# Hand-over of split weight panels between the scalar, vector and tensor engines in half-panel steps, with the semaphore counts and the down-projection loop adapted

A Trainium2 kernel in raw Bass, reviewed for correctness before it was run.

## The reference

~~~python
import jax, jax.numpy as jnp
from jax import lax
import numpy as np
D_MODEL = 2048
BATCH = 1
SEQ = 256
DEPTH = 1
N_META = 16
GLA_HEADS = 4
GLA_KDIM = D_MODEL // 2
GLA_VDIM = D_MODEL
GLA_DK = GLA_KDIM // GLA_HEADS
GLA_DV = GLA_VDIM // GLA_HEADS
GLA_GATE_RANK = 16
GLA_GATE_TAU = 16.0
GLA_CHUNK = 64
MLA_HEADS = D_MODEL // 128
MLA_Q_LORA = D_MODEL // 4
MLA_KV_LORA = D_MODEL // 4
MLA_NOPE = 128
MLA_ROPE = 64
MLA_QK = MLA_NOPE + MLA_ROPE
MLA_V = 128
ROPE_THETA = 10000.0
Q_BLOCK = 128
FF_HIDDEN = -(-(8 * D_MODEL) // (3 * 256)) * 256
EPS = 1e-6
IN_SPLITS = (GLA_KDIM, GLA_KDIM, GLA_VDIM, GLA_VDIM, GLA_GATE_RANK,
             MLA_Q_LORA, MLA_KV_LORA, MLA_ROPE, D_MODEL, D_MODEL)
N_IN = sum(IN_SPLITS)
kernel_name = "hybrid_gla_mla_gated_block"
def rmsnorm(x, g):
    xf = x.astype(jnp.float32)
    y = xf * lax.rsqrt(jnp.mean(xf * xf, axis=-1, keepdims=True) + EPS)
    return (y * g.astype(jnp.float32)).astype(x.dtype)
def rope_tables(length):
    inv = 1.0 / (ROPE_THETA ** (jnp.arange(0, MLA_ROPE, 2, dtype=jnp.float32) / MLA_ROPE))
    ang = jnp.arange(length, dtype=jnp.float32)[:, None] * inv[None, :]
    return jnp.cos(ang), jnp.sin(ang)
def apply_rope(x, cos, sin):
    xf = x.astype(jnp.float32)
    x1, x2 = jnp.split(xf, 2, axis=-1)
    return jnp.concatenate([x1 * cos - x2 * sin, x2 * cos + x1 * sin], axis=-1).astype(x.dtype)
def split_heads(t, n, d):
    b, l, _ = t.shape
    return t.reshape(b, l, n, d).transpose(0, 2, 1, 3)
def gla_chunk(state, xs):
    q, k, v, g = xs
    c = q.shape[2]
    b = jnp.cumsum(g, axis=2)
    qd = q * jnp.exp(b)
    causal = jnp.tril(jnp.ones((c, c), dtype=bool))
    a = jnp.einsum('bhtd,bhsd->bhts', qd, k * jnp.exp(-b))
    a = jnp.where(causal, a, 0.0)
    o = jnp.einsum('bhts,bhsv->bhtv', a, v) + jnp.einsum('bhtd,bhdv->bhtv', qd, state)
    b_last = b[:, :, -1, :]
    new_state = (jnp.exp(b_last)[..., None] * state
                 + jnp.einsum('bhsd,bhsv->bhdv', k * jnp.exp(b_last[:, :, None, :] - b), v))
    return new_state, o
def gla_scan(q, k, v, g):
    bsz, h, length, _ = q.shape
    n_real = length - N_META
    s0 = jnp.zeros((bsz, h, GLA_DK, GLA_DV), jnp.float32)
    s_meta, o_meta = gla_chunk(s0, (q[:, :, :N_META], k[:, :, :N_META],
                                    v[:, :, :N_META], g[:, :, :N_META]))
    n_chunks = n_real // GLA_CHUNK
    def to_chunks(t):
        return jnp.moveaxis(t[:, :, N_META:].reshape(bsz, h, n_chunks, GLA_CHUNK, t.shape[-1]), 2, 0)
    _, o_real = lax.scan(gla_chunk, s_meta, (to_chunks(q), to_chunks(k), to_chunks(v), to_chunks(g)))
    o_real = jnp.moveaxis(o_real, 0, 2).reshape(bsz, h, n_real, GLA_DV)
    return jnp.concatenate([o_meta, o_real], axis=2)
def gla_branch(zq, zk, zv, zr, zlr, gate_w2, gate_b, onorm_g):
    bsz, length, _ = zq.shape
    q = split_heads(zq, GLA_HEADS, GLA_DK).astype(jnp.float32) * (GLA_DK ** -0.5)
    k = split_heads(zk, GLA_HEADS, GLA_DK).astype(jnp.float32)
    v = split_heads(zv, GLA_HEADS, GLA_DV).astype(jnp.float32)
    logit = (zlr @ gate_w2 + gate_b).astype(jnp.float32)
    g = split_heads(jax.nn.log_sigmoid(logit) / GLA_GATE_TAU, GLA_HEADS, GLA_DK)
    o = gla_scan(q, k, v, g).transpose(0, 2, 1, 3)
    o = rmsnorm(o, onorm_g)
    r = zr.reshape(bsz, length, GLA_HEADS, GLA_DV).astype(jnp.float32)
    return (o * jax.nn.silu(r)).astype(zr.dtype).reshape(bsz, length, GLA_VDIM)
def causal_block_attention(q, k, v):
    bsz, h, length, dqk = q.shape
    scale = dqk ** -0.5
    s_m = jnp.einsum('bhqd,bhkd->bhqk', q[:, :, :N_META], k[:, :, :N_META]).astype(jnp.float32) * scale
    s_m = jnp.where(jnp.tril(jnp.ones((N_META, N_META), dtype=bool)), s_m, -1e30)
    o_meta = jnp.einsum('bhqk,bhkd->bhqd', jax.nn.softmax(s_m, axis=-1).astype(v.dtype), v[:, :, :N_META])
    n_real = length - N_META
    n_blocks = n_real // Q_BLOCK
    q_blocks = jnp.moveaxis(q[:, :, N_META:].reshape(bsz, h, n_blocks, Q_BLOCK, dqk), 2, 0)
    key_pos = jnp.arange(length)
    def one_block(args):
        qb, i = args
        q_pos = N_META + i * Q_BLOCK + jnp.arange(Q_BLOCK)
        s = jnp.einsum('bhqd,bhkd->bhqk', qb, k).astype(jnp.float32) * scale
        s = jnp.where(key_pos[None, :] <= q_pos[:, None], s, -1e30)
        p = jax.nn.softmax(s, axis=-1).astype(v.dtype)
        return jnp.einsum('bhqk,bhkd->bhqd', p, v)
    o_real = lax.map(one_block, (q_blocks, jnp.arange(n_blocks)))
    o_real = jnp.moveaxis(o_real, 0, 2).reshape(bsz, h, n_real, v.shape[-1])
    return jnp.concatenate([o_meta, o_real], axis=2)
def mla_branch(zcq, zckv, zkr, q_a_norm_g, w_uq, kv_a_norm_g, w_ukv, q_norm_g, k_norm_g, cos, sin):
    bsz, length, _ = zcq.shape
    q = (rmsnorm(zcq, q_a_norm_g) @ w_uq).reshape(bsz, length, MLA_HEADS, MLA_QK)
    kv = (rmsnorm(zckv, kv_a_norm_g) @ w_ukv).reshape(bsz, length, MLA_HEADS, MLA_NOPE + MLA_V)
    k_nope, v = kv[..., :MLA_NOPE], kv[..., MLA_NOPE:]
    k_rope = jnp.broadcast_to(zkr[:, :, None, :], (bsz, length, MLA_HEADS, MLA_ROPE))
    k = jnp.concatenate([k_nope, k_rope], axis=-1)
    q = rmsnorm(q, q_norm_g)
    k = rmsnorm(k, k_norm_g)
    cs, sn = cos[:, None, :], sin[:, None, :]
    q = jnp.concatenate([q[..., :MLA_NOPE], apply_rope(q[..., MLA_NOPE:], cs, sn)], axis=-1)
    k = jnp.concatenate([k[..., :MLA_NOPE], apply_rope(k[..., MLA_NOPE:], cs, sn)], axis=-1)
    o = causal_block_attention(q.transpose(0, 2, 1, 3), k.transpose(0, 2, 1, 3), v.transpose(0, 2, 1, 3))
    return o.transpose(0, 2, 1, 3).reshape(bsz, length, MLA_HEADS * MLA_V)
def setup_inputs(seed: int = 0) -> dict:
    key = jax.random.key(seed)
    ks = jax.random.split(key, 20)
    f32 = jnp.float32
    def nrm(k, shape, fan_in):
        return jax.random.normal(k, shape, f32) * (fan_in ** -0.5)
    def gain(k, shape):
        return 1.0 + 0.02 * jax.random.normal(k, shape, f32)
    return {
        "x": jax.random.normal(ks[0], (BATCH, SEQ, D_MODEL), f32),
        "meta_tokens": jax.random.normal(ks[1], (N_META, D_MODEL), f32),
        "norm1_g": gain(ks[2], (DEPTH, D_MODEL)),
        "w_in": nrm(ks[3], (DEPTH, D_MODEL, N_IN), D_MODEL),
        "gla_gate_w2": nrm(ks[4], (DEPTH, GLA_GATE_RANK, GLA_KDIM), GLA_GATE_RANK),
        "gla_gate_b": 0.1 * jax.random.normal(ks[5], (DEPTH, GLA_KDIM), f32),
        "gla_onorm_g": gain(ks[6], (DEPTH, GLA_DV)),
        "w_branch_a": nrm(ks[7], (DEPTH, GLA_VDIM, D_MODEL), GLA_VDIM),
        "q_a_norm_g": gain(ks[8], (DEPTH, MLA_Q_LORA)),
        "w_uq": nrm(ks[9], (DEPTH, MLA_Q_LORA, MLA_HEADS * MLA_QK), MLA_Q_LORA),
        "kv_a_norm_g": gain(ks[10], (DEPTH, MLA_KV_LORA)),
        "w_ukv": nrm(ks[11], (DEPTH, MLA_KV_LORA, MLA_HEADS * (MLA_NOPE + MLA_V)), MLA_KV_LORA),
        "q_norm_g": gain(ks[12], (DEPTH, MLA_QK)),
        "k_norm_g": gain(ks[13], (DEPTH, MLA_QK)),
        "w_branch_b": nrm(ks[14], (DEPTH, MLA_HEADS * MLA_V, D_MODEL), MLA_HEADS * MLA_V),
        "w_out": nrm(ks[15], (DEPTH, D_MODEL, D_MODEL), D_MODEL),
        "norm2_g": gain(ks[16], (DEPTH, D_MODEL)),
        "w_gate_up": nrm(ks[17], (DEPTH, D_MODEL, 2 * FF_HIDDEN), D_MODEL),
        "w_down": nrm(ks[18], (DEPTH, FF_HIDDEN, D_MODEL), FF_HIDDEN),
    }
def reference(x, meta_tokens, norm1_g, w_in, gla_gate_w2, gla_gate_b, gla_onorm_g, w_branch_a,
              q_a_norm_g, w_uq, kv_a_norm_g, w_ukv, q_norm_g, k_norm_g, w_branch_b, w_out,
              norm2_g, w_gate_up, w_down):
    bsz, seq, d = x.shape
    meta = jnp.broadcast_to(meta_tokens[None].astype(x.dtype), (bsz, N_META, d))
    h_res = jnp.concatenate([meta, x], axis=1)
    cos, sin = rope_tables(h_res.shape[1])
    split_idx = np.cumsum(IN_SPLITS)[:-1].tolist()
    for l in range(DEPTH):
        h = rmsnorm(h_res, norm1_g[l])
        z = h @ w_in[l]
        zq, zk, zv, zr, zlr, zcq, zckv, zkr, za, zb = jnp.split(z, split_idx, axis=-1)
        y_a = gla_branch(zq, zk, zv, zr, zlr, gla_gate_w2[l], gla_gate_b[l], gla_onorm_g[l]) @ w_branch_a[l]
        y_b = mla_branch(zcq, zckv, zkr, q_a_norm_g[l], w_uq[l], kv_a_norm_g[l], w_ukv[l],
                         q_norm_g[l], k_norm_g[l], cos, sin) @ w_branch_b[l]
        merged = jax.nn.sigmoid(za) * y_a + jax.nn.sigmoid(zb) * y_b
        h_res = h_res + merged @ w_out[l]
        h2 = rmsnorm(h_res, norm2_g[l])
        gu = h2 @ w_gate_up[l]
        g, u = gu[..., :FF_HIDDEN], gu[..., FF_HIDDEN:]
        h_res = h_res + (jax.nn.silu(g) * u) @ w_down[l]
    return h_res[:, N_META:]
_drawn_inputs = setup_inputs
def setup_inputs(seed=0):
    import zlib
    import numpy as np
    out = dict(_drawn_inputs(seed))
    spreads = {}
    factors = {'norm1_g': 3.769,
     'gla_gate_b': 3.622,
     'gla_onorm_g': 7.954,
     'q_a_norm_g': 8.0,
     'kv_a_norm_g': 8.0,
     'q_norm_g': 8.0,
     'k_norm_g': 8.0,
     'norm2_g': 13.071}
    for name, (base, spread) in spreads.items():
        noise = np.random.default_rng([zlib.crc32(name.encode()), seed]).standard_normal(out[name].shape)
        drawn = base * np.exp(spread * noise) if base else spread * noise
        out[name] = __import__('jax').numpy.asarray(drawn.astype(out[name].dtype))
    for name, factor in factors.items():
        out[name] = (out[name] * factor).astype(out[name].dtype)
    return out
~~~

## The kernel before

This version passed the check below.

Parts that the change does not touch are left out, as marked.

~~~python
from contextlib import ExitStack
import numpy as np
import concourse.bass as bass
from concourse import mybir
F32 = mybir.dt.float32
F32R = mybir.dt.float32r
I32 = mybir.dt.int32
ACT = mybir.ActivationFunctionType
ALU = mybir.AluOpType
P = 128
D = 2048
META = 16
SEQ = 256
L = META + SEQ
KT = D // P
EPS = 1e-6
GLA_HEADS, DK, DV, RANK, TAU, CHUNK = 4, 256, 512, 16, 16.0, 64
HEADS, LORA, NOPE, ROPE, DVM = 16, 512, 128, 64, 128
QK = NOPE + ROPE
LT = LORA // P
FF = 5632
FT = FF // P
NEG = -1e30
LN_EXP = "natural_log_exp_and_others"
C_Q, C_K, C_V, C_R = 0, 1024, 2048, 4096
C_LR = 6144
C_CQ = C_LR + RANK
C_CKV = C_CQ + LORA
C_KR = C_CKV + LORA
C_ZA = C_KR + ROPE
C_ZB = C_ZA + D
PANEL = 2048
RAW, SPL = 4, 2
PAIRS = HEADS // 2
P_LAT = 1
P_MLA, N_MLA = P_LAT + 8, 4
P_GLA, N_GLA = P_MLA + N_MLA * PAIRS, 12
P_MRG, N_MRG = P_GLA + N_GLA * GLA_HEADS, 12
P_OUT, N_OUT = P_MRG + N_MRG * 4, 4
P_FF, N_FF = P_OUT + N_OUT * 4, 4
P_DN, N_DN = P_FF + N_FF * (FF // 256), 4
PANELS = P_DN + N_DN * (FT // 4)
G_1, G_2, G_O, G_QA, G_KVA, G_QN, G_QR, G_KN, G_KR, G_B, G_ALL = 0, 16, 32, 36, 40, 44, 45, 46, 47, 48, 56
TOK = ((0, META), (META, META + P), (META + P, L))
# ... lines 45 to 48 left out
class Chain:
    def __init__(self, eng, sem):
        self.eng, self.sem, self.total, self.base, self.k = eng, sem, 0, 0, 0
    def link(self, ins):
        self.k += 1
        ins.then_inc(self.sem, 1)
        self.eng.wait_ge(self.sem, self.base + self.k)
    def enter(self, turn, per):
        self.close()
        self.base, self.per = turn * per + self.total, per
# ... lines 59 to 65 left out
def build(nc, x, meta, w_in, w2, w_a, w_uq, w_ukv, w_b, w_out, w_gu, w_dn, gains, consts, out):
    ctx = ExitStack()
    with ctx:
        def sem(name):
            return ctx.enter_context(nc.semaphore(name))
        BASE = 16512
        top = [0]
        def put(name, shape, dt=F32, at=None):
            size = -(-4 * int(np.prod(shape[1:])) // 32) * 32
            if at is None:
# ... lines 76 to 204 left out
        psum = ctx.enter_context(nc.psum_tensor("psum", [P, 8, 512], F32))
        def pair(b, n):
            return psum[:, b:b + 2, 0:n]
        raw_in = [sem(f"raw_in{s}") for s in range(RAW)]
        hi_done = sem("hi_done")
        lo_done = sem("lo_done")
        used = sem("used")
        act_own, dve_own, pool_own = sem("act_own"), sem("dve_own"), sem("pool_own")
        block = ctx.enter_context(nc.Block())
        def after(p0, per, i, j):
            return i * per + (p0 + j + 1)
        def raw_value(p0, per, i, j):
            p = p0 + j
            return i * (16 * per // RAW) + 16 * (p // RAW + 1)
        def slot(p0, j, n):
            return (p0 + j) % n
        UQ_PARTS = ((0, NOPE, 0), (NOPE, QK, LT * 2 * NOPE))
        def uq_part(t, a, b, at, from_raw):
            if from_raw:
                return t[:, 0:LT * 2 * QK].rearrange("p (k h c) -> p k h c", k=LT, h=2)[:, :, :, a:b]
            return t[:, at:at + LT * 2 * (b - a)].rearrange("p (k h c) -> p k h c", k=LT, h=2)
        S = {}
        def s(name):
            if name not in S:
                S[name] = sem(name)
            return S[name]
        FREE = {"pe": ("norm_sums", "o_added", "p_turned"),
                "act": ("sr_out", "o_out", "ro_done", "sg_done"),
                "dve": ("x2_out0", "x2_out1", "af_done", "gated", "merged", "a_lo_done")}
        def free_at_start(eng, owner):
            for name in FREE[owner]:
                eng.sem_inc(s(name), 1)
        @block.sync
        def _(sp):
            def load(p0, per, i, j, dst, src):
                if p0 + j >= RAW:
                    sp.wait_ge(lo_done, after(p0, per, i, j) - RAW)
                sp.dma_start(dst, src).then_inc(raw_in[slot(p0, j, RAW)], 16)
            def wide(p0, per, i, j, w, row0, col0):
                dst = raw[slot(p0, j, RAW)][:, :].rearrange("p (k c) -> p k c", k=8)
                src = w[row0:row0 + 8 * P, :].rearrange("(k p) c -> p k c", p=P)[:, :, bass.ds(col0, 256)]
                load(p0, per, i, j, dst, src)
            sp.dma_start(ident[:, :], consts["ident"]).then_inc(s("ident_in"), 16)
            sp.dma_start(xm[:, :], meta).then_inc(s("xm_in"), 16)
            xv = x.rearrange("o (t p) d -> p (o t) d", p=P)
            for f in range(4):
                sp.dma_start(xn[:, :, f * 512:(f + 1) * 512], xv[:, :, f * 512:(f + 1) * 512]).then_inc(s(f"xn_in{f}"), 16)
            sp.dma_start(gain[:, :], gains).then_inc(s("gain_in"), 16)
            small = raw[0][:, 0:KT * (RANK + ROPE)].rearrange("p (k c) -> p k c", k=KT)
            wk = w_in.rearrange("(k p) c -> p k c", p=P)
            sp.dma_start(small[:, :, 0:RANK], wk[:, :, C_LR:C_LR + RANK]).then_inc(s("lr_in"), 16)
            sp.dma_start(small[:, :, RANK:], wk[:, :, C_KR:C_KR + ROPE]).then_inc(raw_in[0], 16)
            for j in range(3):
                wide(P_LAT, 8, 0, j, w_in, (j % 2) * 8 * P, C_CQ + 256 * (j // 2))
            for t, name in ((rot2, "rot2"), (halves, "halves"), (dup, "dup"), (causal, "causal"), (cos2, "cos2"), (sin2, "sin2"),
                            (inchunk, "inchunk"), (keep, "keep")):
                sp.dma_start(t[:], consts[name]).then_inc(s(f"const_{name}"), 16)
            for j in range(3, 8):
                wide(P_LAT, 8, 0, j, w_in, (j % 2) * 8 * P, C_CQ + 256 * (j // 2))
# ... lines 264 to 273 left out
            with sp.Fori(0, GLA_HEADS) as i:
                for j, col in enumerate((C_K, C_Q)):
                    for kh in range(2):
                        wide(P_GLA, N_GLA, i, 2 * j + kh, w_in, kh * 8 * P, i * DK + col)
                    if j == 0:
                        sp.wait_ge(s("om_out"), PAIRS)
                        sp.dma_start(w2h[:, :], w2[:, bass.ds(i * DK, DK)]).then_inc(s("w2_in"), 16)
                for b in range(2):
                    for kh in range(2):
                        wide(P_GLA, N_GLA, i, 4 + 2 * b + kh, w_in, kh * 8 * P, i * DV + (C_V + 256 * b))
                for b in range(2):
                    for kh in range(2):
                        wide(P_GLA, N_GLA, i, 8 + 2 * b + kh, w_in, kh * 8 * P, i * DV + (C_R + 256 * b))
            with sp.Fori(0, 4) as i:
                for b in range(2):
                    for j, (w, col) in enumerate(((w_in, C_ZA), (w_a, 0), (w_b, 0))):
                        for kh in range(2):
                            step = P >> j
                            at = (i * (512 // step) + 256 * b // step) * step + col if j else i * 512 + (col + 256 * b)
                            wide(P_MRG, N_MRG, i, 6 * b + 2 * j + kh, w, kh * 8 * P, at)
            with sp.Fori(0, 4) as i:
                for b in range(2):
                    for kh in range(2):
                        wide(P_OUT, N_OUT, i, 2 * b + kh, w_out, kh * 8 * P, i * 512 + 256 * b)
                    sp.wait_ge(used, after(P_MRG, N_MRG, 3, 11))
                    sp.wait_ge(used, after(P_OUT, N_OUT, i, 2 * b + 1) - N_OUT)
                    sp.dma_start(xs[:, b], xv[:, :, bass.ds(i * 512 + 256 * b, 256)]).then_inc(s(f"xs_in{b}"), 16)
            with sp.Fori(0, FF // 256) as i:
                for j in range(2):
                    for kh in range(2):
                        wide(P_FF, N_FF, i, 2 * j + kh, w_gu, kh * 8 * P, i * 256 + FF * j)
            dn = w_dn.rearrange("(g k p) c -> g p k c", p=P, k=4)
            with sp.Fori(0, FT // 4) as i:
                for c in range(4):
                    load(P_DN, N_DN, i, c, raw[slot(P_DN, c, RAW)][:, :].rearrange("p (k c) -> p k c", k=4),
                         dn[bass.ds(i, 1), :, :, c * 512:(c + 1) * 512].rearrange("g p k c -> p (g k) c"))
            ov = out.rearrange("o (t p) d -> p (o t) d", p=P)
            for c in range(4):
                sp.wait_ge(s("yn_done"), 2 * (c + 1))
                sp.dma_start(ov[:, :, c * 512:(c + 1) * 512], yn[:, c % 2]).then_inc(s(f"out_done{c}"), 16)
            for c in range(4):
                sp.wait_ge(s(f"out_done{c}"), 16)
        @block.gpsimd
        def _(pool):
            own = Chain(pool, pool_own)
            def mult(o, a):
                return nc.gpsimd.tensor_tensor(o, a, a, ALU.mult)
            nc.gpsimd.memset(ones[:, :], 1.0).then_inc(s("ones_set"), 1)
            pool.wait_ge(s("lat_lo"), 2)
# ... lines 323 to 330 left out
            with pool.Fori(0, GLA_HEADS) as i:
                pool.wait_ge(s("o_out"), i + 2)
                og = o_gla[:, bass.ds(i * 4, 4), :]
                nc.gpsimd.tensor_tensor(osq[:, :, :], og, og, ALU.mult).then_inc(s("o_sq"), 1)
            pool.wait_ge(used, after(P_MRG, N_MRG, 3, 11))
            own.link(nc.gpsimd.memset(ssum[:, :, :], 0.0))
            with pool.Fori(0, 4) as i:
                own.enter(i, 4)
                for b in range(2):
                    pool.wait_ge(s(f"x2_out{b}"), i + 2)
                    xb = x2[:, bass.ds(i * 4 + 2 * b, 2), :]
                    own.link(nc.gpsimd.tensor_tensor(x2sq[:, :, :], xb, xb, ALU.mult))
                    own.link(nc.gpsimd.tensor_tensor(ssum[:, :, :], ssum[:, :, :], x2sq[:, :, :], ALU.add))
# ... lines 344 to 346 left out
        @block.scalar
        def _(act):
            own = Chain(act, act_own)
            free_at_start(act, "act")
            A = nc.scalar.activation
            def split(p0, per, i, j, n=PANEL, uq=False):
                if p0 + j >= PANELS and isinstance(i, int) and i == 0:
                    return
                act.wait_ge(raw_in[slot(p0, j, RAW)], raw_value(p0, per, i, j))
                if p0 + j >= SPL:
                    act.wait_ge(used, after(p0, per, i, j) - SPL)
                hi, src = whi[slot(p0, j, SPL)], raw[slot(p0, j, RAW)]
                if uq:
                    for part in UQ_PARTS:
                        last = A(uq_part(hi, *part, False), uq_part(src, *part, True), ACT.Copy)
                else:
                    last = A(hi[:, 0:n], src[:, 0:n], ACT.Copy)
                last.then_inc(hi_done, 1)
            def panel_over(p0, per, i, j, uq=False):
                split(p0, per, i, j + SPL, uq=uq)
                act.wait_ge(used, after(p0, per, i, j))
            def rstd(o, sums, n):
                own.link(A(o, sums, ACT.Ln, bias=EPS, scale=1.0 / n))
                return A(o, o, ACT.Exp, scale=-0.5)
            act.preload_act_table_set(LN_EXP)
            for f in range(KT):
                act.wait_ge(s("x_turned"), f + 1)
# ... lines 374 to 387 left out
            for b in range(4):
                side, lo, n = (0, META, SEQ) if b < 2 else (1, 0, L)
                for kh in range(2):
                    panel_over(P_LAT, 8, 0, 2 * b + kh, uq=b == 3 and kh == 0)
                A(lat[:, side, 2 * (b % 2):2 * (b % 2) + 2, lo:L], pair(2 * (b % 2), n), ACT.Copy).then_inc(s("lat_out"), 1)
                if b % 2:
                    act.wait_ge(s("lat_sums"), side + 1)
                    rstd(rlat[:, side, lo:L], psum[:, 6 + side, 0:n], LORA).then_inc(s("rlat_done"), 1)
                    act.wait_ge(s("lat_done"), side + 1)
                    A((cq_hi if side == 0 else ckv_hi)[:, :, :], lat[:, side, :, lo:L], ACT.Copy).then_inc(s("lat_hi"), 1)
            def pt_out(i):
                act.wait_ge(s("p_turned"), i + 1)
# ... lines 400 to 407 left out
            def mla_turn(i, first, last):
# ... lines 409 to 426 left out
                panel_over(P_MLA, N_MLA, i, 3)
                A(zb[:, bass.ds(i * 2, 2), :], pair(0, SEQ), ACT.Copy).then_inc(s("zb_out"), 1)
                act.wait_ge(s("nb_done"), i + 1)
                for h in range(2):
# ... lines 431 to 443 left out
            own.leave(1)
            def gla_turn(i, per):
                own.enter(i, per)
                panel_over(P_GLA, N_GLA, i, 0)
# ... lines 448 to 481 left out
                act.wait_ge(s("o_added"), i + 2)
                A(o_gla[:, bass.ds(i * 4, 4), :], psum[:, 6:8, :].rearrange("p b (v q) -> p (b v) q", q=SEQ), ACT.Copy).then_inc(s("o_out"), 1)
                panel_over(P_GLA, N_GLA, i, 11)
                A(sr[:, 2:4, :], pair(2, SEQ), ACT.Silu).then_inc(s("sr_out"), 1)
# ... lines 486 to 495 left out
            for n, (dst, src) in enumerate(((o_hi_g, o_gla), (o_hi_m, o_mla))):
                for q in range(4):
                    A(dst[:, 4 * q:4 * q + 4, :], src[:, 4 * q:4 * q + 4, :], ACT.Copy).then_inc(s("o_hi"), 1)
            with act.Fori(0, 4) as i:
                for b in range(2):
# ... lines 501 to 504 left out
                    A(sa[:, :, :], pair(0, SEQ), ACT.Sigmoid).then_inc(s("sa_done"), 1)
                    A(sb[:, :, :], zb[:, bass.ds(i * 4 + 2 * b, 2), :], ACT.Sigmoid).then_inc(s("sb_done"), 1)
                    for j in range(2, 6):
                        panel_over(P_MRG, N_MRG, i, 6 * b + j)
                    act.wait_ge(s("mf_done"), blk + 1)
                    A(m_hi[:, bass.ds(i * 4 + 2 * b, 2), :], mf[:, :, :], ACT.Copy).then_inc(s("m_hi_done"), 1)
            with act.Fori(0, 4) as i:
                for j in range(4):
# ... lines 513 to 519 left out
            with act.Fori(0, FF // 256) as i:
# ... lines 521 to 526 left out
                act.wait_ge(s("af_done"), i + 2)
                A(a_hi[:, bass.ds(i * 2, 2), :], af[:, :, :], ACT.Copy).then_inc(s("a_hi_done"), 1)
            last_turn = FT // 4 - 1
            with act.Fori(0, last_turn) as i:
                for c in range(4):
                    panel_over(P_DN, N_DN, i, c)
            for c in range(2):
                split(P_DN, N_DN, last_turn, c + 2)
            for c in range(4):
                act.wait_ge(s("y_turned"), c + 1)
                if c >= 2:
                    act.wait_ge(s(f"out_done{c - 2}"), 16)
                A(yn[:, c % 2, 0, :], psum[:, 2 * c, :], ACT.Copy).then_inc(s("yn_done"), 1)
                A(yn[:, c % 2, 1, :], psum[:, 2 * c + 1, :], ACT.Copy).then_inc(s("yn_done"), 1)
        @block.vector
        def _(dve):
            own = Chain(dve, dve_own)
            V = nc.vector
            free_at_start(dve, "dve")
            def split(p0, per, i, j, n=PANEL, uq=False):
                dve.wait_ge(hi_done, after(p0, per, i, j))
                k = slot(p0, j, SPL)
                lo, hi, src = wlo[k], whi[k], raw[slot(p0, j, RAW)]
                if uq:
                    for part in UQ_PARTS:
                        last = V.tensor_tensor(uq_part(lo, *part, False), uq_part(src, *part, True),
                                               uq_part(hi, *part, False).bitcast(F32), ALU.subtract)
                else:
                    last = V.tensor_tensor(lo[:, 0:n], src[:, 0:n], hi[:, 0:n].bitcast(F32), ALU.subtract)
                last.then_inc(lo_done, 1)
            def panel_over(p0, per, i, j, uq=False):
                split(p0, per, i, j + SPL, uq=uq)
                dve.wait_ge(used, after(p0, per, i, j))
            for f in range(KT):
                dve.wait_ge(s("xT_out"), f + 1)
                V.tensor_tensor(xsq[:, f, :], xT[:, f, :], xT[:, f, :], ALU.mult).then_inc(s("x_sq"), 1)
            dve.wait_ge(s("r1_done"), 1)
            dve.wait_ge(s("gain_in"), 16)
            for q in range(4):
# ... lines 566 to 569 left out
            for q in range(4):
                dve.wait_ge(s("h_hi_done"), q + 1)
                V.tensor_tensor(h_lo[:, 4 * q:4 * q + 4, :], xT[:, 4 * q:4 * q + 4, :],
                                h_hi[:, 4 * q:4 * q + 4, :].bitcast(F32), ALU.subtract).then_inc(s("h_lo_done"), 1)
                if q == 0:
                    split(0, 1, 0, 0, KT * (RANK + ROPE))
# ... lines 576 to 579 left out
            V.tensor_tensor(krsq[:, :], kr[:, :], kr[:, :], ALU.mult).then_inc(s("kr_sq"), 1)
            V.tensor_scalar(krg[:, :], kr[:, :], gain[0:ROPE, G_KR:G_KR + 1], None, ALU.mult).then_inc(s("krg_done"), 1)
            for b in range(4):
                side, lo = (0, META) if b < 2 else (1, 0)
# ... lines 584 to 596 left out
                if b % 2:
# ... lines 598 to 605 left out
                    V.tensor_tensor(lw[:, :, :], lat[:, side, :, lo:L], hi[:, :, :].bitcast(F32),
                                    ALU.subtract).then_inc(s("lat_lo"), 1)
            def half(h):
                return slice(ROPE * h, ROPE * h + ROPE)
            def mla_turn(i, last_one):
# ... lines 611 to 638 left out
                own.link(last)
                V.tensor_scalar(nb[:, :], mx[:, :], -(QK ** -0.5), None, ALU.mult).then_inc(s("nb_done"), 1)
                dve.wait_ge(s("p_exp"), 2 * i + 2)
                own.link(V.reciprocal(rs[:, :], sm[:, :]))
# ... lines 643 to 719 left out
            for n, (dst, src, hi) in enumerate(((o_lo_g, o_gla, o_hi_g), (o_lo_m, o_mla, o_hi_m))):
                for q in range(4):
                    t = slice(4 * q, 4 * q + 4)
                    dve.wait_ge(s("o_hi"), 4 * n + q + 1)
                    V.tensor_tensor(dst[:, t, :], src[:, t, :], hi[:, t, :].bitcast(F32), ALU.subtract).then_inc(s("o_lo"), 1)
            with dve.Fori(0, 4) as i:
                own.enter(i, 4)
                for b in range(2):
# ... lines 728 to 738 left out
                    t = bass.ds(i * 4 + 2 * b, 2)
                    V.tensor_tensor(m_lo[:, t, :], mf[:, :, :], m_hi[:, t, :].bitcast(F32), ALU.subtract).then_inc(s("merged"), 1)
            own.leave(4)
            with dve.Fori(0, 4) as i:
                for b in range(2):
                    for kh in range(2):
                        panel_over(P_OUT, N_OUT, i, 2 * b + kh)
                    V.tensor_copy(x2[:, bass.ds(i * 4 + 2 * b, 2), :], pair(2 * b, SEQ)).then_inc(s(f"x2_out{b}"), 1)
            dve.wait_ge(s("r2_done"), 1)
            for q in range(4):
# ... lines 749 to 753 left out
                V.tensor_tensor(h2_lo[:, 4 * q:4 * q + 4, :], h2f[:, :, :],
                                h2_hi[:, 4 * q:4 * q + 4, :].bitcast(F32), ALU.subtract).then_inc(s("h2_lo_done"), 1)
                dve.wait_ge(s("h2_lo_done"), q + 1)
            with dve.Fori(0, FF // 256) as i:
# ... lines 758 to 763 left out
                t = bass.ds(i * 2, 2)
                V.tensor_tensor(a_lo[:, t, :], af[:, :, :], a_hi[:, t, :].bitcast(F32), ALU.subtract).then_inc(s("a_lo_done"), 1)
            last_turn = FT // 4 - 1
            with dve.Fori(0, last_turn) as i:
                for c in range(4):
                    panel_over(P_DN, N_DN, i, c)
            for c in range(4):
                if c < 2:
                    split(P_DN, N_DN, last_turn, c + 2)
                dve.wait_ge(used, after(P_DN, N_DN, last_turn, c))
                if c >= 2:
                    dve.wait_ge(s("y_turned"), c - 1)
                V.tensor_tensor(yT[:, c % 2], x2[:, 4 * c:4 * c + 4, :],
                                psum[:, 2 * c:2 * c + 2, :].rearrange("p b (v q) -> p (b v) q", q=SEQ), ALU.add).then_inc(s("y_done"), 1)
        @block.tensor
        def _(pe):
            M = nc.tensor.matmul
            free_at_start(pe, "pe")
            def three(o, a, b, start, stop, skip=False):
                M(o, a[0], b[0], start=start, stop=False, skip_group_check=skip)
                M(o, a[0], b[1], start=False, stop=False, skip_group_check=skip)
                return M(o, a[1], b[0], start=False, stop=stop, skip_group_check=skip)
            def panel(p0, per, i, j):
                pe.wait_ge(lo_done, after(p0, per, i, j))
                k = slot(p0, j, SPL)
                return whi[k], wlo[k]
            def wide(p0, per, i, j, kh, b0, src, lo=META, start=True):
                hi_lo = [w[:, :].rearrange("p (k c) -> p k c", k=8) for w in panel(p0, per, i, j)]
                n = L - lo if src is h_pair else SEQ
                for k in range(8):
                    kk = 8 * kh + k
                    rhs = [t[:, kk, lo:L] if src is h_pair else t[:, kk, :] for t in src]
                    for m in range(2):
                        lhs = [w[:, k, m * P:(m + 1) * P] for w in hi_lo]
                        last = three(psum[:, b0 + m, 0:n], lhs, rhs, start and kh == 0 and k == 0, kh == 1 and k == 7)
                last.then_inc(used, 1)
            h_pair = (h_hi, h_lo)
            pe.wait_ge(s("ident_in"), 16)
            pe.wait_ge(s("xm_in"), 16)
            def x_sum(f):
                pe.wait_ge(s("x_sq"), f + 1)
                return M(psum[:, 4, 0:L], ones[:, :], xsq[:, f, :], start=f == 0, stop=f == KT - 1)
            pe.wait_ge(s("ones_set"), 1)
            for f in range(KT):
                if f % 4 == 0:
                    pe.wait_ge(s(f"xn_in{f // 4}"), 16)
                if f >= 4:
                    pe.wait_ge(s("xT_out"), f - 3)
                cols = slice(f * P, (f + 1) * P)
                nc.tensor.transpose(psum[:, f % 4, 0:META], xm[:, cols], ident[0:META, 0:META])
                for t in range(2):
                    last = nc.tensor.transpose(psum[:, f % 4, META + t * P:META + (t + 1) * P], xn[:, t, cols], ident[:, :])
                last.then_inc(s("x_turned"), 1)
                if f >= 4:
                    x_sum(f - 4)
            for f in range(KT - 4, KT):
                last = x_sum(f)
            last.then_inc(s("x_sums"), 1)
            hi_lo = [w[:, 0:KT * (RANK + ROPE)].rearrange("p (k c) -> p k c", k=KT) for w in panel(0, 1, 0, 0)]
            for k in range(KT):
                if k % 4 == 0:
                    pe.wait_ge(s("h_lo_done"), k // 4 + 1)
                rhs = [t[:, k, :] for t in h_pair]
                three(psum[0:RANK, 0, 0:L], [w[:, k, 0:RANK] for w in hi_lo], rhs, k == 0, k == KT - 1)
                last = three(psum[0:ROPE, 1, 0:L], [w[:, k, RANK:] for w in hi_lo], rhs, k == 0, k == KT - 1)
            last.then_inc(used, 1)
            def lat_sum(side):
                lo = META if side == 0 else 0
                pe.wait_ge(s("lat_sq"), 2 * side + 2)
                for k in range(LT):
                    last = M(psum[:, 6 + side, 0:L - lo], ones[:, :], latsq[:, side, k, lo:L], start=k == 0, stop=k == LT - 1)
                last.then_inc(s("lat_sums"), 1)
            for b in range(4):
# ... lines 837 to 840 left out
                for kh in range(2):
                    wide(P_LAT, 8, 0, 2 * b + kh, kh, 2 * (b % 2), h_pair, META if b < 2 else 0)
                    if b == 0 and kh == 0:
                        pe.wait_ge(s("krg_done"), 1)
                        pe.wait_ge(s("const_dup"), 16)
                        M(psum[:, 4, 0:L], dup[:, 0, :], krg[:, :], start=True, stop=True)
                        M(psum[:, 5, 0:L], dup[:, 1, :], krg[:, :], start=True, stop=True).then_inc(s("kr_dup"), 1)
                    if b == 2 and kh == 0:
                        lat_sum(0)
            lat_sum(1)
            def mla_norms(i):
# ... lines 852 to 859 left out
                pe.wait_ge(s("vm_out"), i + 1)
                M(psum[:, 7, 0:SEQ], rot2[:, :], qrg[:, :], start=True, stop=True).then_inc(s("norm_sums"), 1)
            def mla_scores(i):
                pe.wait_ge(s("qk_done"), i + 1)
# ... lines 864 to 870 left out
            def mla_turn_p(i):
                T = nc.tensor.transpose
# ... lines 873 to 880 left out
            def mla_pv(i):
                pe.wait_ge(s("pt_out"), i)
                for h in range(2):
                    o = psum[:, 5, h * SEQ:(h + 1) * SEQ]
                    M(o, vm0[:, h, :], pt0[:, h, :], start=True, stop=False)
                    M(o, vm[:, 0, h, :], pt1[:, h, :], start=False, stop=False)
                    last = M(o[:, P:SEQ], vm[:, 1, h, :], pt2[:, h, :], start=False, stop=True)
                last.then_inc(s("pv_done"), 1)
            def mla_turn(i, first):
                hi_lo = panel(P_MLA, N_MLA, i, 0)
                nope = [uq_part(w, *UQ_PARTS[0], False) for w in hi_lo]
                rope = [w[:, LT * 2 * NOPE:LT * 2 * QK].rearrange("p (k c) -> p k c", k=LT) for w in hi_lo]
                if first:
                    pe.wait_ge(s("lat_lo"), 1)
                    pe.wait_ge(s("lat_out"), 4)
                else:
                    pe.wait_ge(s("zb_out"), i)
                c_q = (cq_hi, cq_lo)
                for h in range(2):
                    for k in range(LT):
                        three(psum[:, 0, h * SEQ:(h + 1) * SEQ], [w[:, k, h, :] for w in nope], [t[:, k, :] for t in c_q],
                              k == 0, k == LT - 1)
                for k in range(LT):
                    last = three(psum[:, 1, 0:SEQ], [w[:, k, :] for w in rope], [t[:, k, :] for t in c_q],
                                 k == 0, k == LT - 1)
                last.then_inc(used, 1)
                if not first:
                    mla_turn_p(i)
                hi_lo = [w[:, :].rearrange("p (k h c) -> p k h c", k=LT, h=2) for w in panel(P_MLA, N_MLA, i, 1)]
                if first:
                    pe.wait_ge(s("lat_lo"), 2)
                for h in range(2):
                    for k in range(LT):
                        three(psum[:, 2 + h, 0:L], [w[:, k, h, 0:NOPE] for w in hi_lo], [ckv_hi[:, k, :], ckv_lo[:, k, :]],
                              k == 0, k == LT - 1)
                if not first:
                    pe.wait_ge(s("pt_out"), i)
                for t, (a, b) in enumerate(TOK):
                    o = psum[0:META, 1, SEQ:2 * SEQ] if t == 0 else psum[:, 7, (t - 1) * SEQ:t * SEQ]
                    o = o.rearrange("p (h d) -> p h d", h=2)
                    for k in range(LT):
                        last = three(o, [ckv_hi[:, k, a:b], ckv_lo[:, k, a:b]], [w[:, k, :, NOPE:] for w in hi_lo],
                                     k == 0, k == LT - 1)
                last.then_inc(used, 1)
                if not first:
                    mla_pv(i)
                pe.wait_ge(s("vm_out"), i + 1)
                wide(P_MLA, N_MLA, i, 2, 0, 0, h_pair)
                if not first:
                    pe.wait_ge(s("om_out"), i)
                mla_norms(i)
                wide(P_MLA, N_MLA, i, 3, 1, 0, h_pair)
                mla_scores(i)
            pe.wait_ge(s("const_rot2"), 16)
            pe.wait_ge(s("const_halves"), 16)
            mla_turn(0, True)
            with pe.Fori(1, PAIRS) as i:
                mla_turn(i, False)
            mla_turn_p(PAIRS)
            mla_pv(PAIRS)
            def values(i, j, kh, b0, bm):
                hi_lo = [w[:, :].rearrange("p (k c) -> p k c", k=8) for w in panel(P_GLA, N_GLA, i, j)]
                for k in range(8):
                    kk = 8 * kh + k
                    for t, (a, b) in enumerate(TOK):
                        o = psum[0:META, bm, 0:256] if t == 0 else psum[:, b0 + t - 1, 0:256]
                        last = three(o, [h_hi[:, kk, a:b], h_lo[:, kk, a:b]], [w[:, k, :] for w in hi_lo],
                                     kk == 0, kk == KT - 1)
                last.then_inc(used, 1)
            def gla_turn(i):
                G = (P_GLA, N_GLA, i)
                pe.wait_ge(s("sr_out"), i * 2 + 1)
                wide(*G, 0, 0, 0, h_pair, 0)
                pe.wait_ge(s("w2_in"), i * 16 + 16)
                pe.wait_ge(s("o_out"), i + 1)
                for dt in range(2):
                    last = M(psum[:, 6 + dt, 0:L], w2h[:, dt * P:(dt + 1) * P], lrT[:, :], start=True, stop=True)
                last.then_inc(s("logits"), 1)
                wide(*G, 1, 1, 0, h_pair, 0)
# ... lines 960 to 965 left out
                T = nc.tensor.transpose
                for dt in range(2):
                    d = slice(dt * P, (dt + 1) * P)
                    T(psum[:, 6, d], kd[:, dt, META:META + P], ident[:, :])
                    T(psum[0:META, 6, DK + dt * P:DK + (dt + 1) * P], kd[:, dt, 0:META], ident[:, :])
# ... lines 971 to 1025 left out
            def merge_turn(i, first):
                for b in range(2):
                    G = (P_MRG, N_MRG, i)
# ... lines 1029 to 1038 left out
                    for kh in range(2):
                        wide(*G, 6 * b + 4 + kh, kh, 4, (o_hi_m, o_lo_m))
            merge_turn(0, True)
            with pe.Fori(1, 4) as i:
                merge_turn(i, False)
            pe.wait_ge(s("merged"), 9)
            with pe.Fori(0, 4) as i:
                for b in range(2):
                    pe.wait_ge(s(f"x2_out{b}"), i + 1)
                    for kh in range(2):
                        hi_lo = [w[:, :].rearrange("p (k c) -> p k c", k=8) for w in panel(P_OUT, N_OUT, i, 2 * b + kh)]
                        for k in range(8):
                            kk = 8 * kh + k
                            for m in range(2):
                                last = three(psum[:, 2 * b + m, 0:SEQ], [w[:, k, m * P:(m + 1) * P] for w in hi_lo],
                                             [m_hi[:, kk, :], m_lo[:, kk, :]], kk == 0, False, skip=True)
                        if kh == 0:
                            last.then_inc(used, 1)
                    pe.wait_ge(s(f"xs_in{b}"), i * 16 + 16)
                    for m in range(2):
                        for t in range(2):
                            last = M(psum[:, 2 * b + m, t * P:(t + 1) * P], xs[:, b, t, m * P:(m + 1) * P], ident[:, :],
                                     start=False, stop=t == 1, skip_group_check=True)
                    last.then_inc(used, 1)
            pe.wait_ge(s("x2_sum"), 1)
            M(psum[:, 4, 0:SEQ], ones[:, :], ssum[:, 0, :], start=True, stop=True).then_inc(s("x2_sums"), 1)
            pe.wait_ge(s("h2_lo_done"), 4)
            with pe.Fori(0, FF // 256) as i:
                pe.wait_ge(s("sg_done"), i + 1)
                for kh in range(2):
                    wide(P_FF, N_FF, i, kh, kh, 0, (h2_hi, h2_lo))
                pe.wait_ge(s("af_done"), i + 1)
                for kh in range(2):
                    wide(P_FF, N_FF, i, 2 + kh, kh, 2, (h2_hi, h2_lo))
            def down(i, c, first, last_one):
                hi_lo = [w[:, :].rearrange("p (k c) -> p k c", k=4) for w in panel(P_DN, N_DN, i, c)]
                for m in range(4):
                    o = psum[:, 2 * c + m // 2, (m % 2) * SEQ:(m % 2 + 1) * SEQ]
                    for k in range(4):
                        rhs = [t[:, bass.ds(i * 4 + k, 1), :].rearrange("p a q -> p (a q)") for t in (a_hi, a_lo)]
                        last = three(o, [w[:, k, m * P:(m + 1) * P] for w in hi_lo], rhs,
                                     first and k == 0 and m % 2 == 0, last_one and k == 3, skip=True)
                last.then_inc(used, 1)
            pe.wait_ge(s("a_lo_done"), FF // 256 + 1)
            for c in range(4):
                down(0, c, True, False)
            last_turn = FT // 4 - 1
            with pe.Fori(1, last_turn) as i:
                for c in range(4):
# ... lines 1088 to 1095 left out
            for c in range(4):
                down(last_turn, c, False, True)
                if c:
                    turn(c - 1)
            turn(3)
def tables():
# ... lines 1102 to 1111 left out
    ang = np.tile(np.arange(L, dtype=f32)[None, :] * inv[:, None], (4, 1))
# ... lines 1113 to 1115 left out
    return {
# ... lines 1117 to 1119 left out
        "dup": np.stack([np.tile(eye, (1, 2)), np.tile(swap, (1, 2))], 1),
# ... lines 1121 to 1126 left out
def kernel(x, meta_tokens, norm1_g, w_in, gla_gate_w2, gla_gate_b, gla_onorm_g, w_branch_a, q_a_norm_g, w_uq,
# ... lines 1128 to 1145 left out
    ap = {n: nc.dram_tensor(n, a.shape, mybir.dt.from_np(a.dtype), kind="ExternalInput").ap() for n, a in arrays.items()}
    out = nc.dram_tensor("out", (1, SEQ, D), F32, kind="ExternalOutput").ap()
# ... lines 1148 to 1156 left out
~~~

## The change

Each weight panel is split into a high part on the scalar engine and a low part on the vector engine, then consumed by three-term matmuls. The change hands panels over in two halves, so matmuls on the first half can start while the second is still being split, and the first half of a split slot can be refilled while the second is still in use. `hi_done`, `lo_done` and `used` now count two per panel, and `after` and its offsets are scaled to match. The down projection runs its `k` loop outermost so that its reads also fall into two column halves.

~~~diff
--- before.py
+++ after.py
@@ -211,9 +211,9 @@
         used = sem("used")
         act_own, dve_own, pool_own = sem("act_own"), sem("dve_own"), sem("pool_own")
         block = ctx.enter_context(nc.Block())
         def after(p0, per, i, j):
-            return i * per + (p0 + j + 1)
+            return i * (2 * per) + 2 * (p0 + j + 1)
         def raw_value(p0, per, i, j):
             p = p0 + j
             return i * (16 * per // RAW) + 16 * (p // RAW + 1)
         def slot(p0, j, n):
@@ -237,9 +237,9 @@
         @block.sync
         def _(sp):
             def load(p0, per, i, j, dst, src):
                 if p0 + j >= RAW:
-                    sp.wait_ge(lo_done, after(p0, per, i, j) - RAW)
+                    sp.wait_ge(lo_done, after(p0, per, i, j) - 2 * RAW)
                 sp.dma_start(dst, src).then_inc(raw_in[slot(p0, j, RAW)], 16)
             def wide(p0, per, i, j, w, row0, col0):
                 dst = raw[slot(p0, j, RAW)][:, :].rearrange("p (k c) -> p k c", k=8)
                 src = w[row0:row0 + 8 * P, :].rearrange("(k p) c -> p k c", p=P)[:, :, bass.ds(col0, 256)]
@@ -295,9 +295,9 @@
                 for b in range(2):
                     for kh in range(2):
                         wide(P_OUT, N_OUT, i, 2 * b + kh, w_out, kh * 8 * P, i * 512 + 256 * b)
                     sp.wait_ge(used, after(P_MRG, N_MRG, 3, 11))
-                    sp.wait_ge(used, after(P_OUT, N_OUT, i, 2 * b + 1) - N_OUT)
+                    sp.wait_ge(used, after(P_OUT, N_OUT, i, 2 * b + 1) - 2 * N_OUT)
                     sp.dma_start(xs[:, b], xv[:, :, bass.ds(i * 512 + 256 * b, 256)]).then_inc(s(f"xs_in{b}"), 16)
             with sp.Fori(0, FF // 256) as i:
                 for j in range(2):
                     for kh in range(2):
@@ -352,17 +352,18 @@
             def split(p0, per, i, j, n=PANEL, uq=False):
                 if p0 + j >= PANELS and isinstance(i, int) and i == 0:
                     return
                 act.wait_ge(raw_in[slot(p0, j, RAW)], raw_value(p0, per, i, j))
-                if p0 + j >= SPL:
-                    act.wait_ge(used, after(p0, per, i, j) - SPL)
                 hi, src = whi[slot(p0, j, SPL)], raw[slot(p0, j, RAW)]
-                if uq:
-                    for part in UQ_PARTS:
-                        last = A(uq_part(hi, *part, False), uq_part(src, *part, True), ACT.Copy)
-                else:
-                    last = A(hi[:, 0:n], src[:, 0:n], ACT.Copy)
-                last.then_inc(hi_done, 1)
+                for half in range(2):
+                    if p0 + j >= SPL:
+                        act.wait_ge(used, after(p0, per, i, j) - 2 * SPL - 1 + half)
+                    if uq:
+                        part = UQ_PARTS[half]
+                        A(uq_part(hi, *part, False), uq_part(src, *part, True), ACT.Copy).then_inc(hi_done, 1)
+                    else:
+                        cols = slice(half * n // 2, (half + 1) * n // 2)
+                        A(hi[:, cols], src[:, cols], ACT.Copy).then_inc(hi_done, 1)
             def panel_over(p0, per, i, j, uq=False):
                 split(p0, per, i, j + SPL, uq=uq)
                 act.wait_ge(used, after(p0, per, i, j))
             def rstd(o, sums, n):
@@ -543,18 +544,19 @@
             own = Chain(dve, dve_own)
             V = nc.vector
             free_at_start(dve, "dve")
             def split(p0, per, i, j, n=PANEL, uq=False):
-                dve.wait_ge(hi_done, after(p0, per, i, j))
                 k = slot(p0, j, SPL)
                 lo, hi, src = wlo[k], whi[k], raw[slot(p0, j, RAW)]
-                if uq:
-                    for part in UQ_PARTS:
-                        last = V.tensor_tensor(uq_part(lo, *part, False), uq_part(src, *part, True),
-                                               uq_part(hi, *part, False).bitcast(F32), ALU.subtract)
-                else:
-                    last = V.tensor_tensor(lo[:, 0:n], src[:, 0:n], hi[:, 0:n].bitcast(F32), ALU.subtract)
-                last.then_inc(lo_done, 1)
+                for half in range(2):
+                    dve.wait_ge(hi_done, after(p0, per, i, j) - 1 + half)
+                    if uq:
+                        part = UQ_PARTS[half]
+                        V.tensor_tensor(uq_part(lo, *part, False), uq_part(src, *part, True),
+                                        uq_part(hi, *part, False).bitcast(F32), ALU.subtract).then_inc(lo_done, 1)
+                    else:
+                        cols = slice(half * n // 2, (half + 1) * n // 2)
+                        V.tensor_tensor(lo[:, cols], src[:, cols], hi[:, cols].bitcast(F32), ALU.subtract).then_inc(lo_done, 1)
             def panel_over(p0, per, i, j, uq=False):
                 split(p0, per, i, j + SPL, uq=uq)
                 dve.wait_ge(used, after(p0, per, i, j))
             for f in range(KT):
@@ -783,11 +785,15 @@
                 M(o, a[0], b[0], start=start, stop=False, skip_group_check=skip)
                 M(o, a[0], b[1], start=False, stop=False, skip_group_check=skip)
                 return M(o, a[1], b[0], start=False, stop=stop, skip_group_check=skip)
             def panel(p0, per, i, j):
-                pe.wait_ge(lo_done, after(p0, per, i, j))
+                pe.wait_ge(lo_done, after(p0, per, i, j) - 1)
                 k = slot(p0, j, SPL)
                 return whi[k], wlo[k]
+            def second_half(p0, per, i, j, last=None):
+                if last is not None:
+                    last.then_inc(used, 1)
+                pe.wait_ge(lo_done, after(p0, per, i, j))
             def wide(p0, per, i, j, kh, b0, src, lo=META, start=True):
                 hi_lo = [w[:, :].rearrange("p (k c) -> p k c", k=8) for w in panel(p0, per, i, j)]
                 n = L - lo if src is h_pair else SEQ
                 for k in range(8):
@@ -795,8 +801,10 @@
                     rhs = [t[:, kk, lo:L] if src is h_pair else t[:, kk, :] for t in src]
                     for m in range(2):
                         lhs = [w[:, k, m * P:(m + 1) * P] for w in hi_lo]
                         last = three(psum[:, b0 + m, 0:n], lhs, rhs, start and kh == 0 and k == 0, kh == 1 and k == 7)
+                    if k == 3:
+                        second_half(p0, per, i, j, last)
                 last.then_inc(used, 1)
             h_pair = (h_hi, h_lo)
             pe.wait_ge(s("ident_in"), 16)
             pe.wait_ge(s("xm_in"), 16)
@@ -820,8 +828,10 @@
                 last = x_sum(f)
             last.then_inc(s("x_sums"), 1)
             hi_lo = [w[:, 0:KT * (RANK + ROPE)].rearrange("p (k c) -> p k c", k=KT) for w in panel(0, 1, 0, 0)]
             for k in range(KT):
+                if k == KT // 2:
+                    second_half(0, 1, 0, 0, last)
                 if k % 4 == 0:
                     pe.wait_ge(s("h_lo_done"), k // 4 + 1)
                 rhs = [t[:, k, :] for t in h_pair]
                 three(psum[0:RANK, 0, 0:L], [w[:, k, 0:RANK] for w in hi_lo], rhs, k == 0, k == KT - 1)
@@ -897,17 +907,19 @@
                     pe.wait_ge(s("zb_out"), i)
                 c_q = (cq_hi, cq_lo)
                 for h in range(2):
                     for k in range(LT):
-                        three(psum[:, 0, h * SEQ:(h + 1) * SEQ], [w[:, k, h, :] for w in nope], [t[:, k, :] for t in c_q],
+                        last = three(psum[:, 0, h * SEQ:(h + 1) * SEQ], [w[:, k, h, :] for w in nope], [t[:, k, :] for t in c_q],
                               k == 0, k == LT - 1)
+                second_half(P_MLA, N_MLA, i, 0, last)
                 for k in range(LT):
                     last = three(psum[:, 1, 0:SEQ], [w[:, k, :] for w in rope], [t[:, k, :] for t in c_q],
                                  k == 0, k == LT - 1)
                 last.then_inc(used, 1)
                 if not first:
                     mla_turn_p(i)
                 hi_lo = [w[:, :].rearrange("p (k h c) -> p k h c", k=LT, h=2) for w in panel(P_MLA, N_MLA, i, 1)]
+                second_half(P_MLA, N_MLA, i, 1)
                 if first:
                     pe.wait_ge(s("lat_lo"), 2)
                 for h in range(2):
                     for k in range(LT):
@@ -920,9 +932,9 @@
                     o = o.rearrange("p (h d) -> p h d", h=2)
                     for k in range(LT):
                         last = three(o, [ckv_hi[:, k, a:b], ckv_lo[:, k, a:b]], [w[:, k, :, NOPE:] for w in hi_lo],
                                      k == 0, k == LT - 1)
-                last.then_inc(used, 1)
+                last.then_inc(used, 2)
                 if not first:
                     mla_pv(i)
                 pe.wait_ge(s("vm_out"), i + 1)
                 wide(P_MLA, N_MLA, i, 2, 0, 0, h_pair)
@@ -945,8 +957,10 @@
                     for t, (a, b) in enumerate(TOK):
                         o = psum[0:META, bm, 0:256] if t == 0 else psum[:, b0 + t - 1, 0:256]
                         last = three(o, [h_hi[:, kk, a:b], h_lo[:, kk, a:b]], [w[:, k, :] for w in hi_lo],
                                      kk == 0, kk == KT - 1)
+                    if k == 3:
+                        second_half(P_GLA, N_GLA, i, j, last)
                 last.then_inc(used, 1)
             def gla_turn(i):
                 G = (P_GLA, N_GLA, i)
                 pe.wait_ge(s("sr_out"), i * 2 + 1)
@@ -1051,8 +1065,10 @@
                             kk = 8 * kh + k
                             for m in range(2):
                                 last = three(psum[:, 2 * b + m, 0:SEQ], [w[:, k, m * P:(m + 1) * P] for w in hi_lo],
                                              [m_hi[:, kk, :], m_lo[:, kk, :]], kk == 0, False, skip=True)
+                            if k == 3:
+                                second_half(P_OUT, N_OUT, i, 2 * b + kh, last)
                         if kh == 0:
                             last.then_inc(used, 1)
                     pe.wait_ge(s(f"xs_in{b}"), i * 16 + 16)
                     for m in range(2):
@@ -1071,12 +1087,14 @@
                 for kh in range(2):
                     wide(P_FF, N_FF, i, 2 + kh, kh, 2, (h2_hi, h2_lo))
             def down(i, c, first, last_one):
                 hi_lo = [w[:, :].rearrange("p (k c) -> p k c", k=4) for w in panel(P_DN, N_DN, i, c)]
-                for m in range(4):
-                    o = psum[:, 2 * c + m // 2, (m % 2) * SEQ:(m % 2 + 1) * SEQ]
-                    for k in range(4):
-                        rhs = [t[:, bass.ds(i * 4 + k, 1), :].rearrange("p a q -> p (a q)") for t in (a_hi, a_lo)]
+                for k in range(4):
+                    if k == 2:
+                        second_half(P_DN, N_DN, i, c, last)
+                    rhs = [t[:, bass.ds(i * 4 + k, 1), :].rearrange("p a q -> p (a q)") for t in (a_hi, a_lo)]
+                    for m in range(4):
+                        o = psum[:, 2 * c + m // 2, (m % 2) * SEQ:(m % 2 + 1) * SEQ]
                         last = three(o, [w[:, k, m * P:(m + 1) * P] for w in hi_lo], rhs,
                                      first and k == 0 and m % 2 == 0, last_one and k == 3, skip=True)
                 last.then_inc(used, 1)
             pe.wait_ge(s("a_lo_done"), FF // 256 + 1)
~~~

## The check

The check is the build for the chip, then a run in the instruction-level simulator with its race detector on. The run must end, and the outputs must be finite and agree with the reference within bounds. The ways it can end:

A. it passes
B. a data race: two accesses to the same memory (SBUF, PSUM or DRAM) that nothing orders, a PSUM bank conflict among them
C. a semaphore race: a wait that different increments can meet, or an increment or clear that is not ordered with a wait and can change what the wait sees
D. deadlock or hang: instructions wait on each other for ever, whether the build finds the cycle, the simulator stops, or the run times out
E. NaN or inf turns up in an output or on the way
F. wrong values: finite, but they differ from the reference by more than the check allows
G. a read of memory that was never written or still holds another tile's data, or an access out of bounds
H. the build refuses the kernel: no space, an operand or instruction that the hardware rules do not allow, or a check of the builder such as low-precision accumulation
I. the chip stops the program with an error

## The review, before the run

**Counts.** Number panels p from 0. `after` is now 2p+2. ACT adds 2 to `hi_done` per panel and DVE adds 2 to `lo_done`.

PE adds 2 to `used` in every consumer:
- `wide` and `values`: at k==3 and at the end.
- Panel 0: at k==8 and at the end.
- MLA j=0: after nope and after rope. MLA j=1: `then_inc(used, 2)`.
- P_OUT: at k==3, plus the end of kh=0 or the residual matmul for kh=1.
- `down`: at k==2 and at the end.

Each of these semaphores has one producing engine, working in order. The largest count is 2·285 = 570.

**Raw slots.** `after(...) - 2 * RAW` is both halves of panel p-4. DVE's second half follows ACT's second read of raw. Safe, also for the interleaved UQ source.

**xs.** `- 2 * N_OUT` is the same panel of the previous turn. Safe.

**Split slots.** The new wait for panel q is `after - 2 * SPL - 1 + half` = 2(q-2)+1+half. Half 0 of q may therefore overwrite the slot once PE has finished the *first* half of q-2. This is safe only if half 0 of q lies inside the columns that the first half of q-2 covered.

- Wide, values and P_OUT: k<4 of 8×256 is columns 0:1024. Matches.
- Down: k<2 of 4×512 is 0:1024. Matches.
- UQ: nope is LT·2·128 = 1024 columns at 0, rope is 1024:1536. Matches its neighbours in slot 1.
- UKV: waits for both halves and releases both at its end. Safe.
- Panel 0: n = 16·80 = 1280, so its halves are 0:640 and 640:1280. **No match.**

Panel 2 (P_LAT j=1) shares split slot 0 with panel 0. Its `after` is 6, so half 0 waits only for `used >= 1`. PE raises that after k=7 of panel 0, when columns 0:640 are finished.

ACT then runs `A(hi[:, cols], src[:, cols], ACT.Copy)` over 0:1024. Meanwhile PE reads `w[:, k, 0:RANK]` and `w[:, k, RANK:]` for k=8..15, which are columns 640:1280. Columns 640:1024 of `whi[0]` are written and read with no order between them.

DVE's low half waits only for `hi_done >= 5`, which inherits the same weak wait, so `wlo[0]` has the same conflict. The old wait was for all of panel 0.

An ACT wait for `used >= 2` placed before that split would close this. The prologue lines are not shown. The LAT loop starts with `panel_over(P_LAT, 8, 0, 0)`, which splits panel 3, so panel 2 is split in the prologue. `panel_over` splits ahead before it waits, so the habitual order leaves the race open. If the prologue first waits for the whole of panel 0 to evacuate lr and kr, the kernel survives. The corrupted weights would also give wrong lr and kr values, but the race detector should report first.

**PSUM in `down`.** With k outermost, at k=0 the start flag is on m=0 and m=2, one per bank. The PSUM page says such a matmul clears the bits of the whole bank, so m=1 and m=3 overwrite and later k accumulate. No second start occurs. The order over k per output is unchanged, so the numerics hold.

**PSUM evacuation.** `panel_over` still waits for the full `after` before any copy out. Safe.

**Deadlock.** ACT finishes both halves of p before p+2. PE's new wait before the second half of p needs only `lo_done` of p. No new cycle appears.

**Build.** `then_inc(used, 2)` on a matmul is unusual; the skill overview speaks of compute semaphores stepping by 1. A refusal is possible but unlikely. The name `half` inside `split` is local and does not disturb DVE's `half(h)`.

**Least trust:** slot 0 passing from the 1280-column panel 0 to the 2048-column panel 2.

A 0.14, B 0.73, C 0.02, D 0.03, E 0.01, F 0.03, G 0.01, H 0.03, I 0.00

Forecast: B.

## The result

The version failed with a data race.

~~~text
RaceCondition: Single-core race (core 0)
WRITE(whi0_53) without proper synchronization with prior op READ(whi0_53) which is PE instruction #114, but this WRITE is only synchronized with PE instructions through #112.
Prior Instruction I-2766 :  PE Matmult out=[dt.float32@psum_set:[[4096, 16], [1, 272]]] in=[dt.float32r@h_lo_70_set+2176:[[4352, 128], [1, 272]], dt.float32r@whi0_53_set+640:[[2048, 128], [1, 16]]] start_tensor_calc=False stop_tensor_calc=False tile_size=(128, 32) tile_position=(0, 0) 
Current Instruction I-747 : ACT Activation wait:S[used]>=1 out=[dt.float32r@whi0_53_set:[[2048, 128], [1, 1024]]] in=[dt.float32@raw2_51_set:[[2048, 128], [1, 1024]], 0, 1, 0] func=ActivationFunctionType.Copy  update:S[hi_done]++1
~~~

## The repair

A later version passed the same check. Against the failing version:

~~~diff
--- before.py
+++ after.py
@@ -824,25 +824,25 @@
                 last.then_inc(s("x_turned"), 1)
                 if f >= 4:
                     x_sum(f - 4)
             for f in range(KT - 4, KT):
                 last = x_sum(f)
             last.then_inc(s("x_sums"), 1)
             hi_lo = [w[:, 0:KT * (RANK + ROPE)].rearrange("p (k c) -> p k c", k=KT) for w in panel(0, 1, 0, 0)]
             for k in range(KT):
                 if k == KT // 2:
-                    second_half(0, 1, 0, 0, last)
+                    second_half(0, 1, 0, 0)
                 if k % 4 == 0:
                     pe.wait_ge(s("h_lo_done"), k // 4 + 1)
                 rhs = [t[:, k, :] for t in h_pair]
                 three(psum[0:RANK, 0, 0:L], [w[:, k, 0:RANK] for w in hi_lo], rhs, k == 0, k == KT - 1)
                 last = three(psum[0:ROPE, 1, 0:L], [w[:, k, RANK:] for w in hi_lo], rhs, k == 0, k == KT - 1)
-            last.then_inc(used, 1)
+            last.then_inc(used, 2)
             def lat_sum(side):
                 lo = META if side == 0 else 0
                 pe.wait_ge(s("lat_sq"), 2 * side + 2)
                 for k in range(LT):
                     last = M(psum[:, 6 + side, 0:L - lo], ones[:, :], latsq[:, side, k, lo:L], start=k == 0, stop=k == LT - 1)
                 last.then_inc(s("lat_sums"), 1)
             for b in range(4):
                 if b > 1:
                     pe.wait_ge(s("lat_out"), b - 1)
~~~

## Which parts matter

Each of these was run through the same check:

- only the part of the repair at lines 833 to 833 (from `second_half(0, 1, 0, 0, last)`) of the failing version: deadlocked ("DeadlockException: Deadlock detected! / simulate(): machine quiescent with 9 timeline(s) still parked — deadlock: /   core 0 I-1706: parked on SemWait { wait: SyncWait { sync_type: semaphore, id: 104, ant_name: Some("hi_done"), wait_mode: sem_ge_imm, wait_value: Some(6), wait_reg: None }, receive_overhead_ns: 7 }")
- only the part of the repair at lines 839 to 839 (from `last.then_inc(used, 1)`) of the failing version: failed with a data race, as before

## Why

**The fault.** Split slot 0 passes from panel 0 to panel 2, and the two panels have different widths. Panel 0 is the small lr/kr panel, split with `KT * (RANK + ROPE)` = 16·80 = 1280 columns. Panel 2 is `P_LAT` with j=1 and has the full 2048 columns. Halving them gives 0:640 for panel 0 and 0:1024 for panel 2.

The new ACT wait is `act.wait_ge(used, after(p0, per, i, j) - 2 * SPL - 1 + half)`. For panel 2, `after(1, 8, 0, 1)` is 2·(1+1+1) = 6. Half 0 therefore waits for 6-4-1 = 1 and half 1 waits for 2.

PE posts the first `used` at `if k == KT // 2:` through `second_half(0, 1, 0, 0, last)`, with `last` the final matmul of k=7. That covers columns 0:640 only. ACT may then write `whi[0]` columns 0:1024 while PE still reads columns 640 onward for k=8 and later.

**The message.** It agrees number for number.
- The write waits on `S[used]>=1`, has 1024 columns, takes `raw2` as source and posts `hi_done`. That is half 0 of panel 2.
- The read is at `whi0` + 640 = 8·80, 16 columns wide. Its moving operand is `h_lo` + 2176 = 8·272. That is the k=8 lr product of high weight and low activation.
- PE issues 16·3 = 48 transposes, 16 `x_sum` matmuls and 8·6 = 48 matmuls for k=0..7, 112 in all. The increment therefore orders the write only after #112. The k=8 reads of the lr columns of `whi[0]` are #113 and #114, and the report names #114.

**The repair.** Two lines change, and both are needed.
- `second_half(0, 1, 0, 0)` no longer posts `used` at k=8. It still waits for the second half of `lo_done`.
- `last.then_inc(used, 2)` gives both counts when panel 0 is finished.

The wait for `used >= 1` can now be met only by the end of panel 0, so every read of `whi[0]` and `wlo[0]` for panel 0 precedes the refill. DVE's low half waits for `hi_done >= 5`, which comes after ACT's wait, so `wlo[0]` is covered too. This is a cure, since it adds the missing order. The cost is that panel 0 is released whole; its matmuls can still start on half a panel.

**The parts.**
- With only the second line, the early increment remains and the race comes back. Panel 0 would then also post three counts in place of two.
- With only the first line, panel 0 posts one count, and the run deadlocks on `hi_done` >= 6.

In code order, the second case goes as follows. DVE has passed `hi_done >= 5` and waits for 6, the second half of panel 2. ACT has posted 5, and its next step is the wait for `used >= 2`. PE has finished panel 0 with `used` = 1. Its next increment is at k==3 of panel 1's `wide`.

So DVE waits for ACT, and ACT waits for PE. DVE has already split panel 1, so `lo_done` does not hold PE. PE must be held by a wait ahead of that `wide`. This is inferred; the message names only the `hi_done` wait.

**Not settled.** The evidence does not show whether the values would have been wrong in the simulator, because the detector stopped the run first. Nor does it say why #114 is named and not #113. The other slot hand-overs are supported by the repaired version passing.

## On a chip

Yes: if ACT gets ahead, PE reads weights of panel 2 in place of the lr/kr panel's for k=8 to 12 (columns 640:1024), giving wrong lr and kr values that depend on timing, and nothing in the code shown would report it. This rests on the code and on the Trainium skill's architecture overview, which calls unsynchronised access by two engines to the same memory a real hazard; no chip run is shown.

## The review in hindsight

The review named the fault, the two instructions and the letter.

The deciding step was to restate the new wait as a geometric condition: half 0 of the new panel must lie inside the columns that the first half of the old one covered. It then tested that layout by layout: "Panel 0: n = 16·80 = 1280, so its halves are 0:640 and 640:1280. **No match.**" Its predicted wait (`used >= 1`), write (0:1024) and first unsafe read (column 640) are the ones in the tool message.

It left open whether an earlier ACT wait for the whole of panel 0 protected the split. The run shows that none did.

The refusal of `then_inc(used, 2)` on a matmul, which it called possible but unlikely, did not come: the repaired version uses it for panel 0 and for MLA j=1, and passes the check.

## What to carry to other kernels

When a buffer hand-over is cut into parts, a part's release covers only the bytes its reader has finished. For every pair of successive users of a slot, check that the next writer's part lies inside what was released. Test the odd-sized first or last user separately, because halves of 1280 and of 2048 columns do not end at the same place. When an early release is removed, keep the total count: the run that dropped the increment without replacing it deadlocked.
